# A change to a kernel

A Trainium2 kernel in raw Bass. Each change is traced through the code before it is run; then its result is given, and at the end why.

## The inputs

From the reference program:

~~~python
D_MODEL = 1024
BATCH = 1
SEQ = 512
DEPTH = 2
GRID_W = 64
CTX_LEN = 256
HEAD_DIM = 64
MIX_WIDTH = D_MODEL
ATT_WIDTH = MIX_WIDTH // 2
RET_WIDTH = MIX_WIDTH // 4
FOURIER_WIDTH = MIX_WIDTH - ATT_WIDTH - RET_WIDTH
ATT_Q_HEADS = ATT_WIDTH // HEAD_DIM
ATT_KV_HEADS = ATT_Q_HEADS // 4
ATT_GROUP = ATT_Q_HEADS // ATT_KV_HEADS
KV_WIDTH = ATT_KV_HEADS * HEAD_DIM
WINDOW = 128
BLOCK = 128
RET_HEADS = RET_WIDTH // HEAD_DIM
RET_CHUNK = 128
FOURIER_GROUPS = 4
FOURIER_DIM = FOURIER_WIDTH // FOURIER_GROUPS
PROJ_SIZES = (ATT_WIDTH, KV_WIDTH, KV_WIDTH, RET_WIDTH, RET_WIDTH, RET_WIDTH, RET_WIDTH, RET_WIDTH, FOURIER_WIDTH)
PROJ_WIDTH = ATT_WIDTH + 2 * KV_WIDTH + 5 * RET_WIDTH + FOURIER_WIDTH
D_FF = 4 * D_MODEL
N_MOD = 6
ROPE_BASE = 10000.0
EPS = 1e-6
NEG_INF = -1e30
kernel_name = 'hybrid_parallel_heads_dit_block'
_drawn_inputs = setup_inputs
def setup_inputs(seed: int = 0) -> dict:
    key = jax.random.key(seed)
    ks = jax.random.split(key, 20)
    f32 = jnp.float32
    def nrm(k, shape, scale):
        return jax.random.normal(k, shape, f32) * scale
    base_logit = jnp.asarray(np.log(2.0 ** (5 + np.arange(RET_HEADS)) - 1.0), f32)
    return {
        'x': nrm(ks[0], (BATCH, SEQ, D_MODEL), 1.0),
        'c': nrm(ks[1], (BATCH, D_MODEL), 1.0),
        'ctx': nrm(ks[2], (BATCH, CTX_LEN, D_MODEL), 1.0),
        'c_ctx': nrm(ks[3], (D_MODEL,), 1.0),
        'w_mod': nrm(ks[4], (DEPTH, D_MODEL, N_MOD * D_MODEL), 0.5 * D_MODEL ** -0.5),
        'b_mod': nrm(ks[5], (DEPTH, N_MOD * D_MODEL), 0.01),
        'norm1_g': 1.0 + nrm(ks[6], (DEPTH, D_MODEL), 0.01),
        'norm2_g': 1.0 + nrm(ks[7], (DEPTH, D_MODEL), 0.01),
        'w_in': nrm(ks[8], (DEPTH, D_MODEL, PROJ_WIDTH), D_MODEL ** -0.5),
        'w_out': nrm(ks[9], (DEPTH, MIX_WIDTH, D_MODEL), MIX_WIDTH ** -0.5),
        'q_norm_g': 1.0 + nrm(ks[10], (DEPTH, HEAD_DIM), 0.01),
        'k_norm_g': 1.0 + nrm(ks[11], (DEPTH, HEAD_DIM), 0.01),
        'attn_sink': nrm(ks[12], (DEPTH, ATT_Q_HEADS), 0.5),
        'ret_decay_logit': base_logit[None, None, :] + nrm(ks[13], (DEPTH, 2, RET_HEADS), 0.1),
        'ret_gn_g': 1.0 + nrm(ks[14], (DEPTH, RET_WIDTH), 0.01),
        'fourier_w': nrm(ks[15], (DEPTH, FOURIER_GROUPS, FOURIER_DIM, FOURIER_DIM), FOURIER_DIM ** -0.5),
        'w_ff1': nrm(ks[16], (DEPTH, D_MODEL, D_FF), D_MODEL ** -0.5),
        'w_ff2': nrm(ks[17], (DEPTH, D_FF, D_MODEL), D_FF ** -0.5),
    }
def setup_inputs(seed=0):
    import zlib
    import numpy as np
    out = dict(_drawn_inputs(seed))
    spreads = {}
    factors = {'norm1_g': 8.0,
     'norm2_g': 8.0,
     'q_norm_g': 8.0,
     'k_norm_g': 8.0,
     'attn_sink': 8.0,
     'ret_gn_g': 8.0}
    for name, (base, spread) in spreads.items():
        noise = np.random.default_rng([zlib.crc32(name.encode()), seed]).standard_normal(out[name].shape)
        drawn = base * np.exp(spread * noise) if base else spread * noise
        out[name] = jnp.asarray(drawn.astype(out[name].dtype))
    for name, factor in factors.items():
        out[name] = (out[name] * factor).astype(out[name].dtype)
    return out
~~~

## The kernel

This version passes the check below. Parts that the changes do not touch are left out, as marked.

~~~python
import concourse.bass as bass
from concourse import mybir
from contextlib import ExitStack
P = 128
D, DEPTH, LAT, CTX = 1024, 2, 512, 256
KT = D // P
NT, NL = (LAT + CTX) // P, LAT // P
COLS = LAT + CTX
HD = 64
FL, FC = LAT // 2 + 1, CTX // 2 + 1
GROUPS = [(0, 512), (512, 512), (1024, 512), (1536, 512), (2048, 256)]
DFF = 4096
# ... lines 13 to 20 left out
MCH = 512
NST = 5
NSA = 4
# ... lines 24 to 34 stand in the diff
        for t in range(NT):
            if layer == DEPTH - 1 and t >= NL and g in (0, 3, 4):
                continue
            out.append((g, t, 256 if (layer == DEPTH - 1 and t >= NL and g == 1) else n))
    return out
def build(nc, a):
    fp32, f32r = mybir.dt.float32, mybir.dt.float32r
    ALU, ACT, AX = mybir.AluOpType, mybir.ActivationFunctionType, mybir.AxisListType.X
    stack = ExitStack()
    def sb(name, shape, dt=fp32):
        return stack.enter_context(nc.sbuf_tensor(name, shape, dt))
    def overlay(*plans):
        got = []
        for n, plan in enumerate(plans):
            inner = ExitStack()
            target = stack if n == len(plans) - 1 else inner
            got.append([target.enter_context(nc.sbuf_tensor(*p)) for p in plan])
            inner.close()
        return got
    X = sb("X", [P, KT, COLS])
# ... lines 55 to 62 stand in the diff
         ("modat", [P, NSA, UE], fp32), ("matt", [P, 2, 2, MCH], fp32), ("kh", [P, 2, COLS], f32r)],
        [("Hhi", [P, 2, CHUNK, COLS], f32r), ("Hlo", [P, 2, CHUNK, COLS], f32r), ("tmpt", [P, 1536], fp32)],
        [("Shi", [P, STASH, UE], f32r), ("Slo", [P, STASH, UE], f32r)],
# ... lines 66 to 76 stand in the diff
    Whi = sb("Whi", [P, 2, UE], f32r)
    Wlo = sb("Wlo", [P, 2, UE], f32r)
    raw3 = macc[:, :, :].rearrange("p a b -> p (a b)")
    raws = [raw[:, 0, :], raw[:, 1, :], raw3]
    whis = [Whi[:, 0, :], Whi[:, 1, :], W3[:, 0, :]]
    wlos = [Wlo[:, 0, :], Wlo[:, 1, :], W3[:, 1, :]]
    ident = sb("ident", [P, P])
# ... lines 84 to 91 stand in the diff
    WCS = sb("WCS", [P, 2, 2, P])
    bmodT = sb("bmodT", [P, DEPTH, NMOD])
    parT = sb("parT", [P, 48])
# ... lines 95 to 97 left out
    qkg = sb("qkg", [P, 2, HD])
    gng = sb("gng", [P, 256])
    sinkb = sb("sinkb", [P, DEPTH, 8])
    nsink = sb("nsink", [P, DEPTH, 8])
# ... lines 102 to 105 left out
    lgp = sb("lgp", [P, 2, 2])
    ZE = sb("ZE", [P, 2, 4])
    CD = sb("CD", [P, 2, 2])
# ... lines 109 to 115 stand in the diff
    es = sb("es", [P, 8])
    gst = sb("gst", [P, 3, 4, 8])
    vm = sb("vm", [P, NT, 4])
# ... lines 119 to 121 left out
    def pb(name, n):
        return stack.enter_context(nc.psum_tensor(name, [P, n], fp32))
    psA, psB, psS = pb("psA", 1024), pb("psB", 1024), pb("psS", 1024)
    pair = [psA, psB]
    ps6, ps7 = pb("ps6", 512), pb("ps7", 512)
    tokbank = [psA[:, 0:512], psA[:, 512:1024], psB[:, 0:512], psB[:, 512:1024], psS[:, 0:512], psS[:, 512:1024]]
    names = """consts_in late_in xa_in xb_in third_hi third_lo mid_step dft_in row_copied row_turned tmp_in stored rows_T par_ready csil_ready mod_pe mod_first mod_used mod_step modp_ready mod_red mod_evac xT_ready x_ready
        stat_sq stat_done sq_sum rt_sqrt rstd_ready rb_ready dve a_full a_hi a_lo_even a_lo_odd hi_done lo_done unit_done proj_ready p_ready qk_var qk_sqrt
        q_ready k_ready rq_ready rk_ready tr_ready tr_evac za_evac zb_evac zc_evac y_ready y_hi y_lo
# ... lines 131 to 137 stand in the diff
    modat_in = [stack.enter_context(nc.semaphore(f"modat_in{i}")) for i in range(NSA)]
    modst_in = [stack.enter_context(nc.semaphore(f"modst_in{i}")) for i in range(NST)]
    evac_index, n = {}, 0
    for l in range(DEPTH):
        for g, t, _ in proj_tiles(l):
            n += 2 if g == 2 else 1
            evac_index[l, g, t] = n
    TT = [NT, NL]
    CW = [COLS, LAT]
    LATENT, CONTEXT, BOTH = (0, LAT), (LAT, COLS), (0, COLS)
# ... lines 148 to 154 left out
    MOD0 = 16
# ... lines 156 to 161 left out
    def columns_of(span):
        return [(c0, c1, s) for c0, c1, s in ((LAT, COLS, 1), (0, LAT, 0)) if span[0] <= c0 and c1 <= span[1]]
    trs = []
    for l in range(DEPTH):
        trs.append([("q", t) for t in range(TT[l])] + [("k", 0)] + [(k, p) for k in ("rq", "rk") for p in range(2)])
# ... lines 167 to 169 left out
    ITEMS = []
    for l in range(DEPTH):
        for b in range(TT[l]):
            for k in range(8):
                ITEMS.append((l, b, k // 2 + 4 * (k % 2), k))
# ... lines 175 to 184 stand in the diff
    def kz_at(e):
        return rs[:, e // 2, (e % 2) * 256:(e % 2) * 256 + 256]
    def cent_at(t):
# ... lines 188 to 199 left out
    def mod_loads(w):
        return (w - MOD0) // 2 + 1 - ((4 if w % 2 else 5) if w >= LATE else 0)
# ... lines 202 to 277 left out
    def _(sp):
        def w_load(u, slot, dst, src, first):
            if not first:
                sp.wait_ge(S["lo_done"], (slot_before(u) if isinstance(u, int) else u - 2) + 1)
            sp.dma_start(dst, src).then_inc(raw_in[slot], 16)
        def m_load(w, slot, dst, src):
            if not isinstance(w, int) or w > MOD0 + 1:
                sp.wait_ge(S["mod_used"], w - 1 - MOD0)
            sp.dma_start(dst, src).then_inc(mod_in[slot], 16)
# ... lines 287 to 300 left out
        def ff2_src(l, c, o):
            return a["w_ff2"][l].rearrange("(k p) n -> p k n", p=P)[:, bass.ds(c * CHUNK, CHUNK), o * 256:(o + 1) * 256]
        def tmp_load(l):
# ... lines 304 to 310 stand in the diff
        con = S["consts_in"]
        sp.dma_start(ident[:, :], a["table"][:, T_ID:T_ID + P]).then_inc(con, 16)
        sp.dma_start(rows[0:96, 0, :], a["b_mod"].rearrange("l (t p) -> (l t) p", p=P)).then_inc(con, 16)
        for i, nme in enumerate(("norm1_g", "norm2_g")):
            sp.dma_start(rows[16 * i:16 * i + 16, 1, :], a[nme].rearrange("l (t p) -> (l t) p", p=P)).then_inc(con, 16)
        sp.dma_start(rows[32:40, 1, :], a["c"].rearrange("o (t p) -> (o t) p", p=P)).then_inc(con, 16)
        sp.dma_start(rows[40:48, 1, :], a["c_ctx"].rearrange("(t p) -> t p", p=P)).then_inc(con, 16)
        def first_mod(i):
            if i >= NST:
                before = i - NST
                sp.wait_ge(S[("mod_first", "mod_pe")[before % 2]], before // 2 + 1)
            w = 8 * (1 - i % 2) + i // 2
            sp.dma_start(modst[:, i % NST, :].rearrange("p (k n) -> p k n", k=2), mod_src(0, w // 4, w % 4)).then_inc(modst_in[i % NST], 16)
        def x_load(half, sem):
            for t in range(NT):
                rows_ = a["x"][0, t * P:(t + 1) * P] if t < NL else a["ctx"][0, (t - NL) * P:(t - NL + 1) * P]
                sp.dma_start(Xin[:, t, half * 512:half * 512 + 512], rows_[:, half * 512:half * 512 + 512]).then_inc(S[sem], 16)
        for i in range(16):
            first_mod(i)
            if i == 2:
                x_load(0, "xa_in")
            if i == 4:
                x_load(1, "xb_in")
# ... lines 334 to 340 stand in the diff
        tmp_load(0)
        def beside(w):
            m_load(w, w % 2, m2(w % 2), mod_src(0, w // 4, w % 4))
        def amid(i):
            if i == 0:
                sp.wait_ge(S["g_cent"], NT)
            if i >= NSA:
                sp.wait_ge(S["mod_used"], MID + i - NSA + 1 - MOD0)
            sp.dma_start(modat[:, i % NSA, :].rearrange("p (k n) -> p k n", k=2), mod_src(0, 7 + i // 4, i % 4)).then_inc(modat_in[i % NSA], 16)
# ... lines 350 to 352 left out
        for l in range(DEPTH):
            u0 = BASE[l]
            for u in range(UP):
                dst = (r2 if u < 16 else r4)((u0 + u) % 2)
                if u0 + u >= 2:
                    w_load(u0 + u, (u0 + u) % 2, dst, proj_src(l, u), False)
# ... lines 359 to 366 left out
            if l:
                sp.wait_ge(S["mod_used"], DFT_FIRST[0] + 3 - MOD0)
            sp.dma_start(dft3[:, :], a["dft_lat"][2]).then_inc(S["dft_in"], 16)
            for k in range(3, NL + (l == 0)):
                sp.wait_ge(S["mod_used"], w + k - 3 + 1 - MOD0)
# ... lines 372 to 379 stand in the diff
                    for i in range(8):
                        amid(i)
                    sp.wait_ge(S["lin_ready"], 1)
# ... lines 383 to 408 left out
            if l == 0:
                sp.wait_ge(S["lin_ready"], UO)
# ... lines 411 to 420 left out
            for i, (w, c, k) in enumerate(last):
                u = uf + 60 + i
                x = raws[slot_of(u)]
                if u == TAIL0:
                    sp.wait_ge(S["mod_evac"], 24)
# ... lines 426 to 429 left out
        for m0, m1 in OUT_PARTS:
            sp.wait_ge(S["out_a"], m1)
            sp.dma_start(a["out"][0].rearrange("(t p) d -> p t d", p=P)[:, :, m0 * P:m1 * P], outs[:, :, m0 * P:m1 * P]).then_inc(S["stored"], 16)
        sp.wait_ge(S["stored"], 16 * len(OUT_PARTS))
    @blk.gpsimd
    def _(pool):
# ... lines 436 to 448 left out
        def rotate(v, t, ready, out_sem):
# ... lines 450 to 454 left out
            nc.gpsimd.tensor_tensor(h4(tmp[:, 0:256]), h4(v), c.unsqueeze(1).to_broadcast([P, 4, HD]), ALU.mult).then_inc(S["rot_step"], 1)
            for f in range(2):
                nc.gpsimd.tensor_tensor(halves(tmp[:, 256:512])[:, :, f, :], halves(v)[:, :, 1 - f, :],
                                        sn[:, f, :].unsqueeze(1).to_broadcast([P, 4, HD // 2]), ALU.mult).then_inc(S["rot_step"], 1)
            steps[0] += 3
            pool.wait_ge(S["rot_step"], steps[0])
            nc.gpsimd.tensor_tensor(v, tmp[:, 0:256], tmp[:, 256:512], ALU.add).then_inc(out_sem, 1)
# ... lines 462 to 466 left out
        def mid(i):
            src, acc, part, wd, w = modat[:, i % NSA, :], matt[:, i // 4], i % 4, 20 + i, MID + i - MOD0
            pool.wait_ge(modat_in[i % NSA], 16 * (i // NSA + 1))
            if i:
                pool.wait_ge(S["mod_used"], w)
# ... lines 472 to 474 left out
            nc.gpsimd.tensor_tensor(acc if part == 0 else macc[:, :, :], x[0], col[0], ALU.mult).then_inc(S["mid_step"], 1)
            pool.wait_ge(S["mid_step"], steps[1])
            if part:
                steps[1] += 1
                nc.gpsimd.tensor_tensor(acc, acc, macc[:, :, :], ALU.add).then_inc(S["mid_step"], 1)
                pool.wait_ge(S["mid_step"], steps[1])
            nc.gpsimd.tensor_tensor(macc[:, :, :], x[1], col[1], ALU.mult).then_inc(S["mod_step"], 3)
            pool.wait_ge(S["mod_step"], wd * 3 + 3)
            nc.gpsimd.tensor_tensor(acc, acc, macc[:, :, :], ALU.add).then_inc(S["mod_used"], 1)
        def low_stash(i):
            if i == 0:
                pool.wait_ge(S["mod_used"], MID + 8 - MOD0)
# ... lines 487 to 490 left out
            nc.gpsimd.tensor_tensor(Slo[:, i, :], raw[:, u % 2, :], Shi[:, i, :], ALU.subtract).then_inc(S["lo_done"], 1)
        low_parts(0, 2)
        for l in range(DEPTH):
# ... lines 494 to 500 stand in the diff
                        pool.wait_ge(S["rq_ready" if i <= 4 else "rk_ready"], i if i <= 4 else i - 4)
                    rotate(Pk[:, i % 4, 256:512] if i < 4 else Pr[:, i % 4, 0:256], i % 4, evac_index[0, 1 if i < 4 else 2, i % 4],
# ... lines 503 to 508 left out
            for j in range(NT - 1):
                for d in range(2):
# ... lines 511 to 516 left out
                    nc.gpsimd.tensor_tensor(kz_at(e).rearrange("p (h d) -> p h d", h=4), Pr[:, t, 0:256].rearrange("p (h d) -> p h d", h=4),
                                            ZE[:, d, :].unsqueeze(2).to_broadcast([P, 4, HD]), ALU.mult).then_inc(S["kz_ready"], 1)
            def decayed_queries(t):
                if t >= 2:
                    pool.wait_ge(S["ret_ready"], l * NT + t - 1)
                for d in range(2):
                    nc.gpsimd.tensor_tensor(xq_at(t).rearrange("p (d q n) -> p d q n", d=2, q=2)[:, d], rqT[:, :, t * P:(t + 1) * P],
                                            XQ[:, d, :, :], ALU.mult).then_inc(S["xq_ready"], 1)
# ... lines 525 to 527 left out
            for t in range(TT[l]):
                pool.wait_ge(S["p_ready"], evac_index[l, 3, t])
                nc.gpsimd.tensor_tensor(Pg[:, t, :].rearrange("p (d n) -> p d n", d=2), Pg[:, t, :].rearrange("p (d n) -> p d n", d=2),
                                        gng[:, :].unsqueeze(1).to_broadcast([P, 2, 256]), ALU.mult).then_inc(S["gg_ready"], 1)
            pool.wait_ge(S["gg_ready"], l * NT + TT[l])
            pool.wait_ge(S["tr_evac"], TR_FIRST[l] + len(trs[l]))
            nc.gpsimd.memset(klk[:, :, 256:512].bitcast(fp32), 0.0).then_inc(S["kl_zero"], 1)
            pool.wait_ge(S["kl_zero"], l + 1)
            for g in range(2):
# ... lines 537 to 540 left out
                nc.gpsimd.tensor_tensor(kl_at(g)[q], thirds(kT[q, :]), thirds(kh[q, g, :]), ALU.subtract).then_inc(S["kl_ready"], 1)
            pool.wait_ge(S["kl_ready"], 2 * l + 2)
            for t in range(TT[l]):
# ... lines 544 to 549 left out
                nc.gpsimd.tensor_tensor(c3, c3, gst[:, t % 3, 3, :].unsqueeze(2).to_broadcast([P, 8, HD]), ALU.mult).then_inc(S["g_gate"], 1)
# ... lines 551 to 553 left out
                nc.gpsimd.tensor_tensor(sum_at(t), cent_at(t)[:, 0:256], cent_at(t)[:, 256:512], ALU.add).then_inc(S["ro_ready"], 1)
# ... lines 555 to 582 left out
    def _(act):
# ... lines 584 to 592 left out
                    sem, value = "mod_used", MOD1 + 48 - MOD0
                hi(slot_of(u), raw_count(u) - 1, sem, value)
        act_count = [0]
        def link(ins):
            ins.then_inc(S["act"], 1)
            act_count[0] += 1
            act.wait_ge(S["act"], act_count[0])
# ... lines 600 to 683 left out
        for l in range(DEPTH):
# ... lines 685 to 689 left out
            for u in range(UP):
                last_of_group = (u % 4 == 3) if u < 16 else (u == 17)
                if last_of_group:
# ... lines 693 to 695 left out
                    for j, (gg, t, w) in enumerate(tiles):
# ... lines 697 to 700 left out
                        dst, src = PG[g][:, t, 0:w], tokbank[t][:, 0:w]
                        if g == 0:
                            dst = dst.rearrange("p (j a d) -> p a j d", j=4, a=2)
# ... lines 704 to 725 left out
            for j, (kind, i) in enumerate(trs[l]):
                act.wait_ge(S["tr_ready"], TR_FIRST[l] + j + 1)
                src = turn_bank(j)
                if kind == "q":
                    dst, src = qT[:, :, i * P:(i + 1) * P], src[:, 0:512].rearrange("p (a b) -> p a b", a=4)
                elif kind == "k":
                    dst, src = kT[:, :], src[:, 0:COLS]
                else:
                    dst, src = (rqT if kind == "rq" else rkT)[:, i, 0:CW[l]], src[:, 0:CW[l]]
# ... lines 735 to 738 left out
            act.wait_ge(S["mod_used"], DFT_FIRST[l] + NL - 1 - MOD0)
            key_hi(0)
            act.wait_ge(S["mod_used"], DFT_FIRST[l] + NL - MOD0)
# ... lines 742 to 744 left out
            if l == 0:
                act.wait_ge(S["mod_used"], DFT_FIRST[0] + NL + 1 - MOD0)
                for s in range(2):
                    zc = psS[:, s * 512:(s + 1) * 512].rearrange("p (a b) -> p a b", a=2)
                    nc.scalar.activation(Zc[:, s, :, 0:FC], zc[:, :, 0:FC], ACT.Copy)
                    nc.scalar.activation(Zc[:, s, :, FC:CTX], zc[:, :, CTX - FC:0:-1], ACT.Copy, scale=1.0 - 2 * s).then_inc(S["zc_evac"], 1)
            key_hi(1)
            def query_hi(b):
                if b >= 2:
                    act.wait_ge(S["s_ready"], ITEM_FIRST[l] + 8 * (b - 1))
                for g in range(2):
                    q = slice(64 * g, 64 * g + 64)
                    nc.scalar.activation(qs[q, b % 2, g, :, :], qT[q, :, b * P:(b + 1) * P], ACT.Copy).then_inc(S["qb_hi"], 1)
            n_items = 8 * TT[l]
            if l == 0:
                act.wait_ge(S["y_ready"], 1)
                nc.scalar.activation(Ahi[:, 6:8, LAT:COLS], psB[:, 0:512].rearrange("p (a b) -> p a b", a=2), ACT.Copy).then_inc(S["y_hi"], 1)
# ... lines 762 to 765 left out
            def retention(s):
                if 1 <= s < TT[l] + 1:
# ... lines 768 to 771 left out
                    nc.scalar.activation(sq_at(t), psS[:, (t % 2) * 512:(t % 2) * 512 + 512], ACT.Square, scale=HD ** -0.5).then_inc(S["g_sq"], 1)
# ... lines 773 to 778 left out
            def attention(s):
                if 2 <= s < n_items + 2:
                    it = ITEM_FIRST[l] + s - 2
                    w = len(KEY_TILES[ITEMS[it][1]]) * P
                    act.wait_ge(S["pt_ready"], it + 1)
                    if it >= 2:
                        act.wait_ge(S["pv_ready"], it - 1)
                    nc.scalar.activation(PTs[:, it % 2, 0:w], psS[:, 0:w], ACT.Copy).then_inc(S["pt_evac"], 1)
                if s < n_items:
                    it = ITEM_FIRST[l] + s
                    _, b, h, k = ITEMS[it]
                    w = len(KEY_TILES[b]) * P
                    q = b % 2
                    act.wait_ge(S["s_max"], it + 1)
# ... lines 793 to 799 stand in the diff
                        act.wait_ge(S["es_in"], l * NT + b + 1)
                        nc.scalar.activation(es[:, :], esi[:, :], ACT.Exp).then_inc(S["es_out"], 1)
                if s >= 12 and (s - 12) % 8 == 0 and (s - 12) // 8 < TT[l]:
# ... lines 803 to 815 left out
            def relu(f, hpar, p, k, value, span, at=0, later=False):
                c0, c1 = span
                act.wait_ge(S["lin_ready"], value)
                nc.scalar.activation(Tb[:, k % 2, c0:c1], pair[p][:, at + c0:at + c1], ACT.Relu).then_inc(S["relu_done"], 1)
                if not later:
                    hidden_hi(f, hpar, k, span)
            def hidden_hi(f, hpar, k, span):
                c0, c1 = span
                act.wait_ge(S["h_full"], f + 1)
                nc.scalar.activation(Hhi[:, hpar, k, c0:c1], Ab[:, k % 2, c0:c1], ACT.Copy).then_inc(S["h_hi"], 1)
# ... lines 826 to 913 left out
    def _(dve):
        V = nc.vector
        counts = {"rq_ready": NL, "rk_ready": NL}
        def link(ins, sem="dve"):
            counts[sem] = counts.get(sem, 0) + 1
            ins.then_inc(S[sem], 1)
            dve.wait_ge(S[sem], counts[sem])
        def bc(ap, axis, shape):
            return ap.unsqueeze(axis).to_broadcast(shape)
        def mod_op(used, w, wd, part, src, acc, kk, s):
# ... lines 924 to 933 left out
            else:
                ins = V.scalar_tensor_tensor(out=acc[:, s, :], in0=src[:, kk * MCH:(kk + 1) * MCH], scalar=col,
# ... lines 936 to 941 left out
        def mod_unit_lat(used, w, wd, part, src, acc):
# ... lines 943 to 945 left out
            else:
                dve.wait_ge(used, w)
                ins = V.scalar_tensor_tensor(out=acc[:, 0, :], in0=src[:, 0:MCH], scalar=col[:, 0], in1=acc[:, 0, :], op0=ALU.mult, op1=ALU.add)
# ... lines 949 to 952 left out
        def mod_reduce(l, chunk, g, streams=2, banks=(ps6[:, :], ps7[:, :])):
            dve.wait_ge(S["modp_ready"], g + 1)
            for s in range(streams):
                V.tensor_reduce(modT[:, l, bass.ds(chunk * 4, 4), s], banks[s].rearrange("p (t k) -> p t k", t=4),
                                axis=AX, op=ALU.add).then_inc(S["mod_red"], 3 - streams)
# ... lines 958 to 1007 left out
        def prep_gains(l):
            dve.wait_ge(S["tmp_in"], 96 * (l + 1))
# ... lines 1010 to 1034 left out
        dve.wait_ge(S["pool_init"], 3)
# ... lines 1036 to 1040 left out
        def start(i):
            dve.wait_ge(modst_in[2 * i % NST], 16 * (2 * i // NST + 1))
            mod_unit(S["mod_first"], i, i, i % 4, modst[:, 2 * i % NST, :], (macc[:, :, :], Ab[:, :, 0:MCH])[i // 4])
        def shifts(c):
            dve.wait_ge(S["row_turned"], c + 1)
            V.tensor_tensor(modT[:, 0, 4 * c:4 * c + 4, :], psS[:, 512 * c:512 * c + 8].rearrange("p (t s) -> p t s", t=4),
                            bc(bmodT[:, 0, 4 * c:4 * c + 4], 2, [P, 4, 2]), ALU.add).then_inc(S["mod_evac"], 1)
# ... lines 1048 to 1059 left out
        norm_full(0, 1)
        mod_reduce(0, 3, 1, 2, (psS[:, 0:512], psS[:, 512:1024]))
        dve.wait_ge(S["mod_evac"], 4)
# ... lines 1063 to 1071 stand in the diff
            for c0, c1, s in columns_of(span):
                last = V.scalar_tensor_tensor(out=X[:, m, c0:c1], in0=pair[p][:, c0:c1], scalar=modT[:, l, 8 * chunk + m, s:s + 1],
                                              in1=X[:, m, c0:c1], op0=ALU.mult, op1=ALU.add)
            last.then_inc(S["resid_done"], 1)
        def late(i, acc):
            w = LATE + i
            dve.wait_ge(mod_in[w % 2], 16 * mod_loads(w))
            mod_unit(S["mod_used"], w - MOD0, 28 + i, i % 4, modraw[:, w % 2, :], acc)
        for l in range(DEPTH):
# ... lines 1081 to 1083 left out
            def rotate(v, nh, C, Sn, r, out_sem):
                n, i = nh * HD, HD // (2 * r)
                v3 = v.rearrange("p (h d) -> p h d", h=nh)
                link(V.tensor_tensor(scr[:, 1, 0:n].rearrange("p (h d) -> p h d", h=nh), v3, bc(C, 1, [P, nh, HD]), ALU.mult))
                vs = v.rearrange("p (h r f i) -> p h r f i", h=nh, r=r, f=2)
                os = scr[:, 2, 0:n].rearrange("p (h r f i) -> p h r f i", h=nh, r=r, f=2)
# ... lines 1090 to 1093 left out
                link(V.tensor_tensor(v, scr[:, 1, 0:n], scr[:, 2, 0:n], ALU.add), out_sem)
# ... lines 1095 to 1110 left out
            def qk(t):
                for v, nh, c0, i, sem in ((Pq[:, t, :], 8, 0, 0, "q_ready"), (Pk[:, t, 0:P], 2, 8, 1, "k_ready")):
# ... lines 1113 to 1118 left out
                    else:
                        link(V.tensor_tensor(v3, v3, bc(qkg[:, i, :], 1, [P, nh, HD]), ALU.mult), sem)
# ... lines 1121 to 1173 left out
            def y_context():
                dve.wait_ge(S["y_hi"], 1)
                V.tensor_tensor(Alo[:, 6:8, LAT:COLS], psB[:, 0:512].rearrange("p (a b) -> p a b", a=2), Ahi[:, 6:8, LAT:COLS], ALU.subtract).then_inc(S["y_lo"], 1)
            def query_lo(b, g):
                dve.wait_ge(S["qb_hi"], 2 * (l * NT + b) + g + 1)
                q, across = slice(64 * g, 64 * g + 64), slice(64 - 64 * g, 128 - 64 * g)
                V.tensor_tensor(qs[across, b % 2, g, :, :], qT[q, :, b * P:(b + 1) * P], qs[q, b % 2, g, :, :], ALU.subtract).then_inc(S["qb_lo"], 1)
            n_items = 8 * TT[l]
            def retention(s):
                if l == 0 and s == 0:
                    y_context()
                if s < TT[l]:
                    t, r = s, l * NT + s
                    dve.wait_ge(S["sc_ready"], r + 1)
                    if t >= 2:
                        dve.wait_ge(S["ret_ready"], r - 1)
                    for d in range(2):
                        V.tensor_tensor(md_at(t, d).rearrange("p (s n) -> p s n", s=2), pair[t % 2][:, :].rearrange("p (s n) -> p s n", s=2)[:, :, 0:256],
                                        decay[:, d, :, :].rearrange("p (s q) n -> p s (q n)", s=2), ALU.mult).then_inc(S["md_ready"], 1)
                if s < 2:
                    query_lo(0, s)
                if 1 <= s < TT[l] + 1:
# ... lines 1196 to 1201 left out
                    V.tensor_tensor(cent_at(t), psS[:, (t % 2) * 512:(t % 2) * 512 + 512], Pg[:, t, :], ALU.mult).then_inc(S["g_cent"], 1)
                    V.reduce_sum(g[:, 1, :], sq_at(t).rearrange("p (h d) -> p h d", h=8), axis=AX).then_inc(S["g_var"], 1)
# ... lines 1204 to 1213 left out
            def attention(s):
                if s >= 10 and (s - 10) % 8 == 0 and (s - 10) // 8 < TT[l]:
                    b = (s - 10) // 8
                    dve.wait_ge(S["es_out"], l * NT + b + 1)
                    link(V.tensor_tensor(es[:, :], es[:, :], den[:, b % 2, :], ALU.add))
                    link(V.reciprocal(es[:, :], es[:, :]))
                if s >= 11 and (s - 11) % 8 == 0 and (s - 11) // 8 < TT[l]:
                    b = (s - 11) // 8
                    dve.wait_ge(S["pv_ready"], ITEM_FIRST[l] + 8 * b + 8)
                    V.tensor_tensor(AO[:, :].rearrange("p (h d) -> p h d", h=8), (ps6, ps7)[b % 2][:, :].rearrange("p (h d) -> p h d", h=8),
                                    bc(es[:, :], 2, [P, 8, HD]), ALU.mult).then_inc(S["ao_ready"], 1)
                if s < n_items:
                    it = ITEM_FIRST[l] + s
# ... lines 1227 to 1236 stand in the diff
                    if k in (5, 6) and b + 1 < TT[l]:
                        query_lo(b + 1, k - 5)
                at = 12 if s == n_items + 4 else 13
                if s >= at and (s - at) % 8 == 0 and (s - at) // 8 < TT[l]:
                    b = (s - at) // 8
# ... lines 1242 to 1256 left out
            def hidden(f, hpar, k, span):
                c0, c1 = span
                dve.wait_ge(S["relu_done"], f + 1)
                V.tensor_tensor(Ab[:, k % 2, c0:c1], Tb[:, k % 2, c0:c1], Tb[:, k % 2, c0:c1], ALU.mult).then_inc(S["h_full"], 1)
                dve.wait_ge(S["h_hi"], f + 1)
                V.tensor_tensor(Hlo[:, hpar, k, c0:c1], Ab[:, k % 2, c0:c1], Hhi[:, hpar, k, c0:c1], ALU.subtract).then_inc(S["h_lo"], 1)
# ... lines 1263 to 1377 left out
    def _(pe):
        mm = nc.tensor.matmul
# ... lines 1380 to 1467 left out
        for l in range(DEPTH):
# ... lines 1469 to 1472 left out
            for u in range(UP):
# ... lines 1474 to 1481 left out
                for t, w in here:
# ... lines 1483 to 1492 left out
                    for kk in range(nk):
# ... lines 1494 to 1498 left out
                        if w < n:
                            cs = slice(kk * n, kk * n + w)
                        else:
                            cs = slice(kk * n, (kk + 1) * n)
# ... lines 1503 to 1523 left out
            for j, (kind, i) in enumerate(trs[l]):
                if j >= 3:
                    pe.wait_ge(S["tr_evac"], TR_FIRST[l] + j - 2)
                dst = turn_bank(j)
# ... lines 1528 to 1560 left out
            for k in range(NL):
# ... lines 1562 to 1564 left out
                tab = dft_home(l, k)
# ... lines 1566 to 1570 left out
            if l == 0:
                dft_wait(pe, 0, NL)
                pe.wait_ge(S["st_ready"], 4 * 8)
                tab = dft_home(0, NL)[:, 0:4 * FC].rearrange("p (s k n) -> p s k n", s=2, k=2)
# ... lines 1575 to 1595 left out
            def retention(s):
                if s < TT[l]:
# ... lines 1598 to 1607 left out
                    last.then_inc(S["sc_ready"], 1)
# ... lines 1609 to 1617 left out
                if s < TT[l]:
# ... lines 1619 to 1621 left out
                    pe.wait_ge(S["xq_ready"], 2 * r + 2)
                    if t >= 2:
                        pe.wait_ge(S["g_cent"], r - 1)
                    for d in range(2):
                        for q in range(2):
                            c0 = (t % 2) * 512 + d * 256 + q * P
                            mm(psS[:, c0:c0 + P], xq_at(t)[:, (2 * d + q) * P:(2 * d + q + 1) * P], SD[:, d, WALK[d].index(t), q, :], start=(d == 0 and q == 0), stop=False)
# ... lines 1629 to 1634 left out
                        last = tr((ps6, ps7)[t % 2][:, q * P:(q + 1) * P], sum_at(t)[:, q * P:(q + 1) * P])
                    last.then_inc(S["rT_ready"], 1)
            def attention(s):
# ... lines 1638 to 1644 stand in the diff
                    g = h // 4
                    q = qs[:, b % 2, g, h % 4, :]
                    if k == 0:
                        pe.wait_ge(S["qb_lo"], 2 * (l * NT + b) + 2)
                    dst = pair[it % 2]
                    if s >= 2:
                        pe.wait_ge(S["s_exp"], it - 1)
                    khg, klg = thirds(kh[:, g, :]), kl_at(g)
# ... lines 1653 to 1669 stand in the diff
                    it = ITEM_FIRST[l] + s - 2
                    nk = len(KEY_TILES[ITEMS[it][1]])
                    pe.wait_ge(S["s_exp"], it + 1)
                    if s in (2, 10):
                        pe.wait_ge(S["y_lo"], 2 + 2 * l + (s == 10))
                    if s >= 3:
                        pe.wait_ge(S["pt_evac"], it)
                    for i in range(nk):
                        last = tr(psS[:, i * P:(i + 1) * P], Pb[:, it % 2, i * P:(i + 1) * P])
                    last.then_inc(S["pt_ready"], 1)
                if 3 <= s < n_items + 3:
                    it = ITEM_FIRST[l] + s - 3
                    _, b, h, k = ITEMS[it]
                    keys = KEY_TILES[b]
                    pe.wait_ge(S["pt_evac"], it + 1)
# ... lines 1685 to 1827 left out
            if l == 0:
# ... lines 1829 to 1845 left out
                for k in range(4):
                    uu = uf + 64 + k
                    pe.wait_ge(S["lo_done"], uu + 1)
                    for o in range(2):
# ... lines 1850 to 1853 left out
                        tile(pair[o], slots(uu), offs[o], Hhi[:, 1], Hlo[:, 1], LATENT).then_inc(S["lin_ready"], 1)
# ... lines 1855 to 1872 left out
            else:
# ... lines 1874 to 1877 left out
                for k in range(4):
                    uu = uf + 60 + k
                    pe.wait_ge(S["lo_done"], uu + 1)
                    for o in range(2):
# ... lines 1882 to 1886 left out
                        tile(pair[m % 2], slots(uu), offs, Hhi[:, 1], Hlo[:, 1], LATENT).then_inc(S["lin_ready"], 1)
# ... lines 1888 to 1891 left out
def tables():
    import numpy as np
    f = np.float32
    i = np.arange(P)
# ... lines 1896 to 1903 stand in the diff
        ang = (pos.astype(f)[:, None] * fr[None, :]).astype(f).astype(np.float64)
        return np.cos(ang), np.sin(ang)
    rc, rsn = cs(tok // 64, 16)
    cc, csn = cs(tok % 64, 16)
    tc, tsn = cs(tok, 32)
    rope = np.stack([np.concatenate([rc, rc, cc, cc], 1), np.concatenate([-rsn, rsn, -csn, csn], 1),
                     np.concatenate([tc, tc], 1), np.concatenate([-tsn, tsn], 1)], 1)
    tab[:, T_ROPE:T_TMP] = rope.reshape(NL, P, 4 * HD).transpose(1, 0, 2).reshape(P, -1)
    t0 = tab[:, T_TMP:]
    kq = i[None, :] - i[:, None]
    t0[:, TMP_DPOS:TMP_DPOS + P] = np.maximum(kq, 0)
    t0[:, TMP_DNEG:TMP_DNEG + P] = np.maximum(-kq, 0)
    t0[:, TMP_MPOS:TMP_MPOS + P] = kq >= 0
    t0[:, TMP_MNEG:TMP_MNEG + P] = kq <= 0
    j = np.arange(HD)
    ang = 2 * np.pi * (np.outer(j, j) % HD) / HD
    for s, m in enumerate((np.cos(ang), -np.sin(ang))):
        for b in range(2):
            t0[b * HD:(b + 1) * HD, TMP_C + s * P + b * HD:TMP_C + s * P + (b + 1) * HD] = m
# ... lines 1923 to 1949 left out
~~~

## The check

Each version is built for the chip and then run in the instruction-level simulator with its race detector on. The run must end, and the outputs must be finite and agree with the reference within bounds. A version can fail by a data race, a semaphore race, a deadlock, NaN or inf, wrong values, a read of memory that it has not written, or a refusal by the build. The simulator fills memory that was never written with NaN and refuses most reads of bytes that still belong to an earlier tile. The race detector takes semaphore waits and drains, with what follows from them, as order. Queue order serves between TensorE's matmuls and transposes, except in the row-tile case below; on another engine it does not order a compute instruction's write after an earlier compute instruction's read, whatever the distance. It also counts as data races, when nothing orders them, two engines on one PSUM bank and 32-partition quadrant, reads included; two matmuls from different row tiles of one tiling mode into one bank and quadrant; and two Pool instructions in which different Q7 cores both read or both write the same 16 partitions, the cores being counted from each operand's start partition. A wait on an engine's compute instruction covers its earlier compute instructions. Most reads of SBUF or PSUM bytes last written under another tensor's name are refused, padding included.

## Change 1, to the kernel above

~~~diff
--- before.py
+++ after.py
@@ -24,11 +24,12 @@
 STASH = 6
 EPS = 1e-6
 WARM = 8
-T_ID, T_MPREV, T_MNEXT, T_ROPE = 0, 128, 256, 384
+T_ID, T_ROPE = 0, 128
 T_TMP = T_ROPE + NL * 256
 TMP_DPOS, TMP_DNEG, TMP_MPOS, TMP_MNEG, TMP_C, TMP_S, TMP_IDX, TMP_XI = 0, 128, 256, 384, 512, 640, 768, 772
 TMP_W = TMP_XI + 2 * P
-TABLE = T_TMP + TMP_W
+T_MASK = T_TMP + TMP_W
+TABLE = T_MASK + 2 * 5 * P
 def proj_tiles(layer):
     out = []
     for g, (_, n) in enumerate(GROUPS):
@@ -55,8 +56,8 @@
     (rs,), (Ahi, Alo) = overlay(
         [("ret_scratch", [P, 24, 512], fp32)],
         [("Ahi", [P, KT, COLS], f32r), ("Alo", [P, KT, COLS], f32r)])
-    (Xin, rows, maskf, modst), (Zc,), (Pb, PTs, AO, klk, modat, matt, kh), (Hhi, Hlo, tmpt), (Shi, Slo), (Pq, Pk, Pr, Pg, Pu) = overlay(
-        [("Xin", [P, NT, D], fp32), ("rows", [P, 2, P], fp32), ("maskf", [P, 2, P], fp32),
+    (Xin, rows, modst), (Zc,), (Pb, PTs, AO, klk, modat, matt, kh), (Hhi, Hlo, tmpt), (Shi, Slo), (Pq, Pk, Pr, Pg, Pu) = overlay(
+        [("Xin", [P, NT, D], fp32), ("rows", [P, 2, P], fp32),
          ("modst", [P, NST, UE], fp32)],
         [("Zc", [P, 2, 2, CTX], fp32)],
         [("Pb", [P, 2, 640], fp32), ("PTs", [P, 2, 640], fp32), ("AO", [P, 512], fp32), ("klk", [P, NT, 512], f32r),
@@ -66,11 +67,12 @@
         [("Pq", [P, NT, 512], fp32), ("Pk", [P, NT, 512], fp32), ("Pr", [P, NT, 512], fp32),
          ("Pg", [P, NT, 512], fp32), ("Pu", [P, NT, 256], fp32)])
     PG = [Pq, Pk, Pr, Pg, Pu]
-    (Tb, Ab, sqb, _, macc), (outs,), (_, _, scr), (qT, kT, rqT, rkT) = overlay(
+    (Tb, Ab, sqb, _, macc), (outs,), (_, _, scr), (_, _, masks), (qT, kT, rqT, rkT) = overlay(
         [("Tb", [P, 2, COLS], fp32), ("Ab", [P, 2, COLS], fp32), ("sqb", [P, 2, COLS], fp32), ("skip_scr", [P, COLS], fp32),
          ("macc", [P, 2, 512], fp32)],
         [("outs", [P, NL, D], fp32)],
         [("skip_q", [P, 4, COLS], fp32), ("skip_k", [P, COLS], fp32), ("scr", [P, 3, 512], fp32)],
+        [("skip_qT", [P, 4, COLS], fp32), ("skip_kT", [P, COLS], fp32), ("masks", [P, 2, 5 * P], fp32)],
         [("qT", [P, 4, COLS], fp32), ("kT", [P, COLS], fp32), ("rqT", [P, 2, COLS], fp32), ("rkT", [P, 2, COLS], fp32)])
     raw = sb("raw", [P, 2, UE])
     (qs,), (W3,), (modraw,) = overlay([("qs", [P, 2, 2, 4, P], f32r)], [("W3", [P, 2, UE], f32r)], [("modraw", [P, 2, UE], fp32)])
@@ -84,8 +86,6 @@
     ones = sb("ones", [P, 1])
     rstd = sb("rstd", [P, 2, NT])
     warm = sb("warm", [P, 1])
-    identr = sb("identr", [P, P], f32r)
-    maskr = sb("maskr", [P, 2, P], f32r)
     rope = sb("rope", [P, NL, 4, HD])
     ropeg = sb("ropeg", [P, NL, 4, HD])
     decay = sb("decay", [P, 2, 4, P])
@@ -109,7 +109,6 @@
     fw = tmpt[:, TMP_W:TMP_W + 2 * HD].rearrange("p (q d) -> p q d", q=2)
     ssq = sb("ssq", [P, NT, 10])
     srt = sb("srt", [P, NT, 10])
-    mx = sb("mx", [P, 2])
     nm = sb("nm", [P, 2, 8])
     den = sb("den", [P, 2, 8])
     esi = sb("esi", [P, 8])
@@ -131,7 +130,7 @@
         kz_ready kv_ready st_ready sc_ready md_ready sd_zero xq_ready gg_ready rot_step ret_ready g_cent g_sq g_gate g_var g_sqrt g_inv v_sum v_ready ro_ready rT_ready rT_hi rT_lo
         kq_hi kl_ready kl_zero qb_hi qb_lo s_ready s_max s_exp pt_ready pt_evac pv_ready es_in es_out ao_ready aoT_ready aoT_hi aoT_lo
         lin_ready relu_done h_full h_hi h_lo resid_done prep_lg prep_e prep_act prep_w prep_wd prep_dm out_T out_a
-        act pool_init mask_ready""".split()
+        act pool_init mask_even mask_odd""".split()
     S = {n: stack.enter_context(nc.semaphore(n)) for n in names}
     raw_in = [stack.enter_context(nc.semaphore(f"raw_in{i}")) for i in range(3)]
     mod_in = [stack.enter_context(nc.semaphore(f"mod_in{i}")) for i in range(2)]
@@ -175,10 +174,9 @@
     ITEM_FIRST = [0, 8 * TT[0]]
     C0, C1 = NL, NL + 1
     KEY_TILES = [[0, 1, C0, C1], [0, 1, C0, C1, 2], [2, 3, C0, C1, 1], [2, 3, C0, C1], [C0, C1], [C0, C1]]
-    def edge_masks(b):
-        if b >= NL:
-            return []
-        return [(i, 0 if kt == b - 1 else 1) for i, kt in enumerate(KEY_TILES[b]) if kt < NL and kt != b]
+    def mask_of(b):
+        w = len(KEY_TILES[b]) * P
+        return masks[:, 1, P:P + w] if b >= NL else masks[:, b % 2, 0:w]
     def zs_at(s):
         r0 = s * KT * COLS + 6 * COLS
         return rs[:, :, :].rearrange("p a b -> p (a b)")[:, r0:r0 + 2 * COLS].rearrange("p (c n) -> p c n", c=2)[:, :, 0:LAT]
@@ -304,7 +302,7 @@
             for i, nme in enumerate(("q_norm_g", "k_norm_g")):
                 sp.dma_start(qkg[:, i, :], a[nme][l].partition_broadcast(P)).then_inc(S["tmp_in"], 16)
             sp.dma_start(gng[:, :], a["ret_gn_g"][l].partition_broadcast(P)).then_inc(S["tmp_in"], 16)
-            sp.dma_start(tmpt[:, 0:TMP_W], a["table"][:, T_TMP:TABLE]).then_inc(S["tmp_in"], 16)
+            sp.dma_start(tmpt[:, 0:TMP_W], a["table"][:, T_TMP:T_MASK]).then_inc(S["tmp_in"], 16)
             for pp in range(2):
                 sp.dma_start(fw[:, pp, :], a["fourier_w"][l, 2 * pp:2 * pp + 2].rearrange("g c d -> (g c) d"))\
                     .then_inc(S["tmp_in"], 16)
@@ -334,7 +332,6 @@
             if i in (11, 13):
                 w_load(i // 2 - 5, i // 2 - 5, r2(i // 2 - 5), proj_src(0, i // 2 - 5), True)
         late_ = S["late_in"]
-        sp.dma_start(maskf[:, :, :], a["table"][:, T_MPREV:T_MPREV + 2 * P].rearrange("p (a b) -> p a b", a=2)).then_inc(late_, 16)
         sp.dma_start(rope[:, :, :, :].rearrange("p a b c -> p (a b c)"), a["table"][:, T_ROPE:T_TMP]).then_inc(late_, 16)
         sp.dma_start(sinkb[:, :, :], a["attn_sink"].partition_broadcast(P)).then_inc(late_, 16)
         sp.dma_start(dlog[:, :, :], a["ret_decay_logit"].rearrange("l a h -> l (a h)").partition_broadcast(P)).then_inc(late_, 16)
@@ -372,8 +369,12 @@
                 src = a["dft_lat"][k] if k < NL else a["dft_ctx"]
                 sp.dma_start(dft_home(l, k)[:, 0:2 * FL if k < NL else 4 * FC], src).then_inc(mod_in[(w + k % 3) % 2], 16)
             for u in range(2, UO):
+                if u == 3:
+                    sp.wait_ge(S["xq_ready"], 2 * (l * NT + TT[l]))
+                    sp.wait_ge(S["sc_ready"], l * NT + TT[l])
+                    for i in (0, 1):
+                        sp.dma_start(masks[:, i, :], a["table"][:, T_MASK + i * 5 * P:T_MASK + (i + 1) * 5 * P]).then_inc(S[("mask_even", "mask_odd")[i]], 16)
                 if l and u == 3:
-                    sp.wait_ge(S["sc_ready"], NT + NL)
                     w_load(THIRD, 2, raws[2].rearrange("p (k n) -> p k n", k=8), ff1_src(l, 2), False)
                 w_load(u0 + UP + u, (u0 + UP + u) % 2, r8((u0 + UP + u) % 2), wo[:, :, u * P:(u + 1) * P], False)
                 if l == 0 and u == 3:
@@ -494,7 +495,7 @@
             if l == 0:
                 norm(0)
                 low_parts(2, 10)
-                pool.wait_ge(S["late_in"], 64)
+                pool.wait_ge(S["late_in"], 48)
                 for i in range(8):
                     low_part(10 + i)
                     if i:
@@ -793,7 +794,7 @@
                     if it >= 2:
                         act.wait_ge(S["pt_ready"], it - 1)
                     nc.scalar.activation(Pb[:, it % 2, 0:w], pair[it % 2][:, 0:w], ACT.Exp, bias=nm[:, q, h:h + 1],
-                                         scale=HD ** -0.5, accum_out=den[:, q, h:h + 1]).then_inc(S["s_exp"], 1)
+                                         scale=-1.0, accum_out=den[:, q, h:h + 1]).then_inc(S["s_exp"], 1)
                     if k == 4 and b + 1 < TT[l]:
                         query_hi(b + 1)
                     if k == 7:
@@ -1063,9 +1064,7 @@
         gain(0, 0, 4, 8)
         for j in range(2, KT):
             norm_full(0, j)
-        link(V.tensor_copy(identr[:, :], ident[:, :]), "mask_ready")
-        dve.wait_ge(S["late_in"], 64)
-        link(V.tensor_copy(maskr[:, :, :], maskf[:, :, :]), "mask_ready")
+        dve.wait_ge(S["late_in"], 48)
         link(V.tensor_scalar(nsink[:, :, :], sinkb[:, :, :], -1.0, None, ALU.mult))
         def resid(l, chunk, m, p, value, span):
             dve.wait_ge(S["lin_ready"], value)
@@ -1227,10 +1226,13 @@
                     _, b, h, k = ITEMS[it]
                     w = len(KEY_TILES[b]) * P
                     dve.wait_ge(S["s_ready"], it + 1)
-                    link(V.reduce_max(mx[:, it % 2:it % 2 + 1], pair[it % 2][:, 0:w], axis=AX))
-                    link(V.tensor_scalar(nm[:, b % 2, h:h + 1], mx[:, it % 2:it % 2 + 1], -HD ** -0.5, nsink[:, l, h:h + 1],
-                                         ALU.mult, ALU.min), "s_max")
+                    if k == 0 and b < 2:
+                        dve.wait_ge(S[("mask_even", "mask_odd")[b]], 16 * (l + 1))
+                    V.tensor_tensor_reduce(out=pair[it % 2][:, 0:w], in0=pair[it % 2][:, 0:w], in1=mask_of(b), scale=-HD ** -0.5,
+                                           scalar=nsink[:, l, h:h + 1], op0=ALU.add, op1=ALU.min,
+                                           accum_out=nm[:, b % 2, h:h + 1]).then_inc(S["s_max"], 1)
                     if k == 7:
+                        dve.wait_ge(S["s_max"], it + 1)
                         if l * NT + b >= 1:
                             dve.wait_ge(S["es_out"], l * NT + b)
                         link(V.tensor_tensor(esi[:, :], nm[:, b % 2, :], sinkb[:, l, :], ALU.add), "es_in")
@@ -1638,7 +1640,6 @@
                 if s == 0:
                     pe.wait_ge(S["md_ready"], 2 * (l * NT + TT[l]))
                     pe.wait_ge(S["kl_ready"], 2 * l + 2)
-                    pe.wait_ge(S["mask_ready"], 2)
                 if s < n_items:
                     it = ITEM_FIRST[l] + s
                     _, b, h, k = ITEMS[it]
@@ -1653,17 +1654,14 @@
                     kts = KEY_TILES[b]
                     two = slice(0, 3, 2) if kts[0] == 0 else slice(1, 3)
                     if len(kts) == 2:
-                        pieces = [(0, 2, dst[:, 0:256], khg[:, 2, :], klg[:, 2, :])]
+                        pieces = [(dst[:, 0:256], khg[:, 2, :], klg[:, 2, :])]
                     else:
-                        pieces = [(0, 4, dst[:, 0:512].rearrange("p (a n) -> p a n", a=2), khg[:, two], klg[:, two])]
+                        pieces = [(dst[:, 0:512].rearrange("p (a n) -> p a n", a=2), khg[:, two], klg[:, two])]
                     if len(kts) == 5:
                         a, cs = kts[4] // 2, slice(kts[4] % 2 * P, kts[4] % 2 * P + P)
-                        pieces.append((4, 5, dst[:, 4 * P:5 * P], khg[:, a, cs], klg[:, a, cs]))
-                    for i0, i1, out, hi_keys, lo_keys in pieces:
+                        pieces.append((dst[:, 4 * P:5 * P], khg[:, a, cs], klg[:, a, cs]))
+                    for out, hi_keys, lo_keys in pieces:
                         mm(out, q, hi_keys, start=True, stop=False)
-                        for i, m in edge_masks(b):
-                            if i0 <= i < i1:
-                                mm(dst[:, i * P:(i + 1) * P], identr[:, :], maskr[:, m, :], start=False, stop=False)
                         last = mm(out, q, lo_keys, start=False, stop=True)
                     last.then_inc(S["s_ready"], 1)
                 if 2 <= s < n_items + 2:
@@ -1896,8 +1894,9 @@
     tab = np.zeros((P, TABLE), f)
     tab[:, T_ID:T_ID + P] = np.eye(P)
     q, k = i[:, None], i[None, :]
-    tab[:, T_MPREV:T_MPREV + P] = np.where(k >= q, 0.0, -1e30)
-    tab[:, T_MNEXT:T_MNEXT + P] = np.where(k <= q, 0.0, -1e30)
+    before, after = np.where(k >= q, 0.0, -1e30), np.where(k <= q, 0.0, -1e30)
+    for at, mask in ((1, after), (4, before), (5, before), (9, after)):
+        tab[:, T_MASK + at * P:T_MASK + (at + 1) * P] = mask
     tok = np.arange(LAT)
     def cs(pos, half):
         fr = (f(10000.0) ** (-np.arange(half, dtype=f) / f(half))).astype(f)
~~~

### Trace

**1. The hunks in order.**
- Table: `T_MPREV` and `T_MNEXT` go, `T_ROPE` becomes 128, and `T_MASK` plus 2*640 columns are appended.
- Overlay 1: `maskf` [P,2,128] goes, so `modst` moves down 256 floats.
- Overlay 2: a plan with `masks` [P,2,640] is added.
- `identr`, `maskr` and `mx` go. Semaphore `mask_ready` becomes `mask_even` and `mask_odd`.
- `edge_masks` becomes `mask_of`. `tmp_load` now ends at `T_MASK`. The `maskf` DMA goes.
- SP at `u == 3` waits for `xq_ready` and `sc_ready`, then loads two masks.
- `late_in` waits drop from 64 to 48 on Pool and DVE.
- ACT exp takes `scale=-1.0`.
- DVE fuses mask, scale and max into `tensor_tensor_reduce`, written back into `pair[it % 2]`.
- PE drops its mask matmuls and the `mask_ready` wait.
- `tables()` builds tiles 1, 4, 5 and 9.

**2. Table bounds.** T_TMP = 128 + 4*256 = 1152. TMP_W = 772 + 256 = 1028, so T_MASK = 2180 and TABLE = 3460. The `tmpt[:, 0:TMP_W]` load takes 1028 columns on both sides. Mask i reads `T_MASK + i*640` to `T_MASK + (i+1)*640`, ending at TABLE. The bounds agree.

**3. Are the mask tiles right per block?**
- Block 0 has keys [0,1,C0,C1]. Tile 1 is next, `after`, at table position 1, and w = 512 stops before tile 4.
- Block 2 has [2,3,C0,C1,1]. Tile 1 is next, and tile 4 is key tile 1, previous, `before`. Both match.
- Block 1 has [0,1,C0,C1,2]. Tile 0 is previous (position 5) and tile 4 is next (position 9).
- Block 3 has [2,3,C0,C1]. Tile 0 is previous.
- Blocks 4 and 5 read `masks[:, 1, P:P + w]` with w = 256, positions 6 and 7, which stay zero from `np.zeros`.

The old `edge_masks` gave the same placement.

**4. Arithmetic.** With the operand names read as (in0 op0 in1)*scale, reduced by op1 starting from `scalar`, out = -(s+m)/8 and nm = min(out, nsink). The old nm was min(-max/8, nsink), the same quantity. Exp computes -1*out + nm = (s+m)/8 + nm, as before. A masked score has out near +1.25e29; the min ignores it and its exp is 0. No inf arises. The Trainium skill does not say how this builder call treats a [P,1] pointer as initial value, so some risk stays on it.

**5. Operand rules.** in0 is PSUM and in1 is SBUF, so only one tensor input is from PSUM. The output is fp32, which "PSUM — Partial Sum Buffer" allows for VectorE writes. The accumulator goes to SBUF. For five tiles w = 640 crosses two banks of one tensor, as the old reduce and exp did.

**6. Where does `masks` lie, in floats?** `skip_qT` is 0..3072, `skip_kT` 3072..3840, `masks` 3840..5120. `rqT` is 3840..5376, `rkT` 5376..6912, `sqb` 3072..4608, `macc` 5376..6400. The last plan (6912) remains the largest. So `masks` overwrites only `rqT` among the live tensors and stays below `macc`, which Pool's `mid` and the THIRD load use.

**7. Can the DMA overwrite `rqT` while it is read?** The readers are PE scores, and Pool's `decayed_queries`, which increments `xq_ready` twice per tile. SP waits for 2*(0+6) = 12 and 6 in layer 0, and for 2*(6+4) = 20 and 10 in layer 1. Those are full counts, so both readers are covered. The older wait for `NT + NL` = 10 at `if l and u == 3` is kept as `l * NT + TT[l]`.

**8. Is each mask there when read?** DVE waits for `mask_even` at b = 0 and `mask_odd` at b = 1, each 16*(l+1). One DMA per semaphore per layer gives 16 and then 32. Block 2 stands behind block 0's wait, and blocks 3, 4 and 5 behind block 1's. Since each semaphore has one transfer in flight, no partial count can be mistaken for another's. Layer 1's DMA follows layer 1's `sc_ready`, far behind layer 0's waits. Both layers read the bytes under the name `masks`.

**9. Deadlock through the new SP wait?** PE `attention(0)` needs all `md_ready`, hence the scores of tile TT-1. In `retention(TT-1)` the same PE function also waits for `xq_ready` 2r+2. Both SP conditions therefore arise before any item reaches DVE's mask wait. SP must pass `u == 2`, whose load waits for the low part of the unit two before it. If that low part came only after attention, it would be a cycle. `amid` stands further down at `u == 3`; `mid(i)` feeds on it and uses `macc`. Layer 1's `sc_ready` wait stood here too, but that proves nothing for timing. The lines producing that `lo_done` are left out, so this remains an unproved risk. It is known that out units 0 and 1 go to `Whi`/`Wlo` slots 0 and 1, which the projection frees.

**10. PSUM order of the new write.** DVE writes `pair[it % 2]` after `s_ready` it+1. ACT reads after `s_max` it+1. PE rewrites for item `it` after `s_exp` it-1, which is the exp of item it-2. With it = 10, exp 8 is complete and DVE's write 8 lies before it. DVE on the other pair touches other banks. Each piece's `start=True` clears its own bank: piece 1 in bank 0, piece 2 in bank 1.

**11. Removed DVE links.** Each item used to wait on its own `s_max`. DVE reads `nm` for `esi` at k == 7, and `dve.wait_ge(S["s_max"], it + 1)` stands before it, covering all eight columns. `es`, `esi` and the reciprocal keep their links. `nm` of block b is rewritten at b+2, long after ACT's reads, through `s_exp` → `s_ready`. The bare `then_inc` counts 1 per item as before.

**12. Shifted `modst`.** Rows are 6144..6400, and slot 0 is now 6400..7424 where it was 6656..7680. Is `tmpt` there? A unit holds 1024 floats and ff2 takes 256 columns per k, so CHUNK = 4. `Hhi` and `Hlo` are 6144 each, so `tmpt` begins at 12288. `modst` ends at 11520, clear of it. `Pr` tile 0 (6144..6656) now meets slot 0. The sixteen first units produce modulation chunks 0 to 3, which the norm needs before any projection can be evacuated into `Pr`, so the dependence orders it.

**13. `late_in`.** The remaining DMAs are rope, sink and dlog: 3*16 = 48. Both printed waits changed. Any other wait would be in unprinted, unchanged lines.

**14. Later writes over `masks`.** `sqb` and `outs` are rewritten after attention has gone through exp, PV, the output projection and `resid`. Each link follows the last `s_max`. Space shrinks by removing `identr`, `maskr` and `mx`.

**15. Weighing.** No printed fault was found. The riskiest new access is the mask DMA into live `rqT` bytes, closed by `sp.wait_ge(S["xq_ready"], 2 * (l * NT + TT[l]))` with the `sc_ready` wait beside it. What remains is the reduce call's semantics or acceptance, and the unseen `lo_done` chain. The forecast is a pass.

Verdict before the run: it passes the check (chance of passing: 77 in 100).

### Result

The version passed the check. It also gave the right result on a Trainium2 chip.

## Why change 1 passed

A near version failed with a data race:

~~~text
RaceCondition: Single-core race (core 0)
WRITE(masks) without proper synchronization with prior op WRITE(kh) which is Activation instruction #130, but this WRITE is only synchronized with Activation instructions through #129. The current op is SDMA packets on HWDGE queue of SP (qSPDynamicHW) engines 0,1,2,3,4,5,6,7,8,9,10,11,12,13,14,15 (#80 on engine 0).
Prior Instruction I-1402 : ACT Activation wait:S[mod_used]>=15 out=[dt.float32r@kh_set:[[1536, 64], [1, 768]]] in=[dt.float32@kT_set:[[768, 64], [1, 768]], 0, 1, 0] func=ActivationFunctionType.Copy  update:S[kq_hi]++1
[cut]
~~~

From that version to this one (the hunks that bear on the fault; 4 others are left out):

~~~diff
--- before.py
+++ after.py
@@ -57,5 +57,5 @@
         [("ret_scratch", [P, 24, 512], fp32)],
         [("Ahi", [P, KT, COLS], f32r), ("Alo", [P, KT, COLS], f32r)])
-    (Xin, rows, modst), (Zc,), (Pb, PTs, AO, klk, modat, matt, kh), (Hhi, Hlo, tmpt), (Shi, Slo), (*_, masks), (Pq, Pk, Pr, Pg, Pu) = overlay(
+    (Xin, rows, modst), (Zc,), (Pb, PTs, AO, klk, modat, matt, kh), (Hhi, Hlo, tmpt), (Shi, Slo), (Pq, Pk, Pr, Pg, Pu) = overlay(
         [("Xin", [P, NT, D], fp32), ("rows", [P, 2, P], fp32),
          ("modst", [P, NST, UE], fp32)],
@@ -65,14 +65,13 @@
         [("Hhi", [P, 2, CHUNK, COLS], f32r), ("Hlo", [P, 2, CHUNK, COLS], f32r), ("tmpt", [P, 1536], fp32)],
         [("Shi", [P, STASH, UE], f32r), ("Slo", [P, STASH, UE], f32r)],
-        [("skip_pq", [P, NT, 512], fp32), ("skip_pk", [P, NT, 512], fp32), ("skip_pr", [P, NT, 512], fp32),
-         ("skip_pg", [P, NT, 512], fp32), ("masks", [P, 2, 5 * P], fp32)],
         [("Pq", [P, NT, 512], fp32), ("Pk", [P, NT, 512], fp32), ("Pr", [P, NT, 512], fp32),
          ("Pg", [P, NT, 512], fp32), ("Pu", [P, NT, 256], fp32)])
     PG = [Pq, Pk, Pr, Pg, Pu]
-    (Tb, Ab, sqb, _, macc), (outs,), (_, _, scr), (qT, kT, rqT, rkT) = overlay(
+    (Tb, Ab, sqb, _, macc), (outs,), (_, _, scr), (_, _, masks), (qT, kT, rqT, rkT) = overlay(
         [("Tb", [P, 2, COLS], fp32), ("Ab", [P, 2, COLS], fp32), ("sqb", [P, 2, COLS], fp32), ("skip_scr", [P, COLS], fp32),
          ("macc", [P, 2, 512], fp32)],
         [("outs", [P, NL, D], fp32)],
         [("skip_q", [P, 4, COLS], fp32), ("skip_k", [P, COLS], fp32), ("scr", [P, 3, 512], fp32)],
+        [("skip_qT", [P, 4, COLS], fp32), ("skip_kT", [P, COLS], fp32), ("masks", [P, 2, 5 * P], fp32)],
         [("qT", [P, 4, COLS], fp32), ("kT", [P, COLS], fp32), ("rqT", [P, 2, COLS], fp32), ("rkT", [P, 2, COLS], fp32)])
     raw = sb("raw", [P, 2, UE])
@@ -370,9 +369,11 @@
                 src = a["dft_lat"][k] if k < NL else a["dft_ctx"]
                 sp.dma_start(dft_home(l, k)[:, 0:2 * FL if k < NL else 4 * FC], src).then_inc(mod_in[(w + k % 3) % 2], 16)
-            sp.wait_ge(S["mod_used"], w + NL + (l == 0) - MOD0)
-            sp.dma_start(masks[:, :, :].rearrange("p a b -> p (a b)"), a["table"][:, T_MASK:TABLE]).then_inc(S["mask_in"], 16)
             for u in range(2, UO):
+                if u == 3:
+                    sp.wait_ge(S["xq_ready"], 2 * (l * NT + TT[l]))
+                    sp.wait_ge(S["sc_ready"], l * NT + TT[l])
+                    for i in (0, 1):
+                        sp.dma_start(masks[:, i, :], a["table"][:, T_MASK + i * 5 * P:T_MASK + (i + 1) * 5 * P]).then_inc(S[("mask_even", "mask_odd")[i]], 16)
                 if l and u == 3:
-                    sp.wait_ge(S["sc_ready"], NT + NL)
                     w_load(THIRD, 2, raws[2].rearrange("p (k n) -> p k n", k=8), ff1_src(l, 2), False)
                 w_load(u0 + UP + u, (u0 + UP + u) % 2, r8((u0 + UP + u) % 2), wo[:, :, u * P:(u + 1) * P], False)
~~~

The change could most easily have broken where `masks` shares bytes with live tensors. It now starts after `skip_qT` and `skip_kT`, at float 3840, and ends at 5120. That lies inside `rqT` (3840 to 5376), above `kT`, and below `macc`. `rqT` has two last readers, the PE scores and Pool's `decayed_queries`. SP waits for both before the load: `sp.wait_ge(S["xq_ready"], 2 * (l * NT + TT[l]))` gives 12, then 20; the `sc_ready` wait gives 6, then 10.

The near version put `masks` after four skips of 3072 floats, at 12288 to 13568. `Pb`, `PTs`, `AO`, `klk`, `modat` and `matt` also sum to 12288, so that is where `kh` starts. Its SP wait was only on `mod_used`. The message names the pair: the SP DMA's WRITE(masks) against WRITE(kh) by Activation instruction #130, I-1402, synchronized only through #129. Ordering the two writes would not have been enough, since attention reads both `kh` and `masks`; a version with that order alone was not run. The rule, from the check and the message: a DMA into shared bytes needs waits or drains, with what follows from them, that cover every earlier access to those bytes by a compute engine. The new placement avoids `kh`, and the two waits cover `rqT`.

The trace in hindsight. The forecast was right. Steps 6 and 7 decided it: they placed `masks` at 3840 to 5120 and covered both readers of `rqT` with the full counts 12 and 6, then 20 and 10. Step 6 did not list `scr`, also at 3840 to 5376, though it holds nothing live then. Step 9 rested on left-out lines for `lo_done`, and step 4 on a guess about `tensor_tensor_reduce`. The result settles both: the build took the call, the run ended, and the values agreed in the simulator and on the chip.

To carry over. When a late DMA fills a buffer overlaid on others, add up every plan's offsets to find every tensor under it, then check that the issuing queue waits for each one's last reader and last writer and that none is still needed beside it.
